# A change to a kernel

A Trainium2 kernel in raw Bass. Each change is traced through the code before it is run; then its result is given, and at the end why.

## The inputs

From the reference program:

~~~python
D_MODEL = 1024
BATCH = 1
SEQ = 128
DEPTH = 1
DEC_BATCH = 1
DEC_SEQ = 256
PAST_LEN = 128
GRID_W = 64
EPS = 1e-6
DA_HEADS = 4
DA_DH = 64
DA_WIDTH = DA_HEADS * 2 * DA_DH
ROPE_BASE = 10000.0
ROPE_F = DA_DH // 4
Q_BLOCK = 128
DN_HEADS = 4
DN_DK = 128
DN_DV = 128
DN_WIDTH = DN_HEADS * DN_DV
DN_CONV = 5
DN_CONV_CH = 2 * DN_HEADS * DN_DK + DN_WIDTH
DN_CHUNK = 64
MIX_WIDTH = DA_WIDTH + DN_WIDTH
IN_SIZES = (DA_WIDTH, DA_WIDTH, DA_WIDTH, DN_HEADS * DN_DK, DN_HEADS * DN_DK, DN_WIDTH, DN_WIDTH, 2 * DN_HEADS, 2 * DN_HEADS)
IN_WIDTH = sum(IN_SIZES)
IN_OFFSETS = tuple(int(o) for o in np.cumsum(IN_SIZES)[:-1])
PEER_HEADS = 8
PEER_DK = 256
N_KEYS = 128
N_EXPERTS = N_KEYS * N_KEYS
PEER_TOPK = 16
kernel_name = 'hybrid_diffattn_gdn_peer_diffusion_step'
~~~

The reference program's inputs, by name, type and shape:

~~~text
x_prompt: float32 [1, 128, 1024]
x_sample: float32 [1, 256, 1024]
cache_k: float32 [1, 1, 128, 8, 64]
cache_v: float32 [1, 1, 128, 4, 128]
state_fwd: float32 [1, 1, 4, 128, 128]
state_bwd: float32 [1, 1, 4, 128, 128]
c: float32 [1, 1024]
c_ctx: float32 [1024]
w_mod: float32 [1, 1024, 6144]
b_mod: float32 [1, 6144]
norm_attn: float32 [1, 1024]
norm_ffn: float32 [1, 1024]
w_in: float32 [1, 1024, 3600]
conv_w: float32 [1, 5, 1536]
a_log: float32 [1, 2, 4]
dt_bias: float32 [1, 2, 4]
dn_norm: float32 [1, 128]
lambda_q1: float32 [1, 64]
lambda_k1: float32 [1, 64]
lambda_q2: float32 [1, 64]
lambda_k2: float32 [1, 64]
subln: float32 [1, 128]
w_out: float32 [1, 1024, 1024]
w_pq: float32 [1, 1024, 2048]
sub_keys: float32 [1, 8, 2, 128, 128]
expert_u: float32 [1, 16384, 1024]
expert_v: float32 [1, 16384, 1024]
norm_out: float32 [1024]
~~~

## The kernel

This version passes the check below. Parts that the changes do not touch are left out, as marked.

~~~python
import numpy as np
import concourse.bass as bass
from concourse import mybir
from contextlib import ExitStack
P = 128
D = 1024
KD = D // P
NT = 3
T = NT * P
DA_H, DA_DH = 4, 64
DN_H = 4
PEER_H, NKEY, TOPK = 8, 128, 16
SLOTS = PEER_H * TOPK
# ... lines 14 to 47 left out
CHUNKS = ([("mod", m, 0) for m in range(4)] + [("dn", 0, 0), ("dn", 1, 0), ("da", 0, 0), ("dn", 2, 0), ("da", 1, 0), ("da", 2, 0)]
          + [("z", 0, 0)]
          + [("mod", m, 0) for m in range(4, 10)]
          + [("out", 0, 0), ("out", 1, 0)] + [("pq", i, 0) for i in range(2)] + [("dn", i, 1) for i in range(3)]
          + [("pq", i, 0) for i in (2, 3)] + [("mod", 10, 0), ("mod", 11, 0)]
# ... lines 53 to 57 left out
RING_OF = [n % 3 if n < LEAD else (n - LEAD) % 2 for n in range(len(CHUNKS))]
BACK = [max([m for m in range(n) if RING_OF[m] == RING_OF[n]], default=None) for n in range(len(CHUNKS))]
THIRD = max(n for n in range(LEAD) if RING_OF[n] == 2)
PAIRS = [[(0, 0), (0, 1)], [(1, 0), (2, 1)], [(2, 0), (1, 1)]]
PAIR_OF = {td: n for n, pair in enumerate(PAIRS) for td in pair}
ROWS = 12
SCRATCH = 8192
STAGES = [(32, [8, 9, 10, 11, 21, 22, 23, 24, 25, 26]), (56, [8, 9, 10, 11, 20, 21, 22, 23, 24, 25, 26]), (64, [8, 9, 10, 11, 20, 25, 26]), (152, [8, 9, 10, 11, 12, 13, 14, 15, 16, 17, 18, 19, 20, 25, 26]), (160, [8, 9, 10, 11, 20, 25, 26]), (208, [4, 5, 6, 7, 8, 9, 10, 11, 20, 25, 26]), (768, [0, 1, 2, 3, 4, 5, 6, 7, 8, 9, 10, 11, 20, 25, 26])]
QUADS = 4
HALF = SLOTS // 2
QUARTER = HALF // 2
BATCHES = HALF // QUADS
FILLS = BATCHES // 4
HALVES = [(0, 0), (0, 1), (1, 0)]
SUMS0 = len(HALVES) * BATCHES
EXTRA0 = ROWS + 13
# ... lines 74 to 83 stand in the diff
def joined(t, n):
    if (t, n) not in SUMS:
        return "gu", t, n
    return ("gw" if t == 1 or n < SLOTS - LAST else "gx", t, n)
def gather_order():
    out = []
    for t, a in HALVES:
        out += [("gu", t, HALF * a + n) for n in range(HALF)]
        out += [("gv", t, a, b, j) for b in range(BATCHES) for j in range(QUADS)]
    out += [("gw", 1, n) for n in range(HALF, SLOTS)] + [("gw", 2, n) for n in range(SLOTS - LAST)]
    return out + [(kind, 2, n) for kind in ("gx", "gy") for n in range(SLOTS - LAST, SLOTS)]
GATHERS = gather_order()
PLACE = {g: n for n, g in enumerate(GATHERS)}
def row_homes():
# ... lines 98 to 104 stand in the diff
        homes = WIDE if g[0] in ("gw", "gx") else [homes for until, homes in STAGES if n < until][0]
        def free_at(slot):
            if last[slot] < 0 and WIDE0 <= slot < WIDE0 + 6:
                return max(last[2 * (slot - WIDE0)], last[2 * (slot - WIDE0) + 1])
            return last[slot]
        slot = min(homes, key=free_at)
        uses[slot] += 1
        under = [slot]
        if last[slot] < 0 and WIDE0 <= slot < WIDE0 + 6:
            under = [2 * (slot - WIDE0), 2 * (slot - WIDE0) + 1]
        out[g] = (slot, 16 * uses[slot], [GATHERS[last[u]] for u in under if last[u] >= 0])
        last[slot] = n
    return out
HOMES = row_homes()
LAST_OF = {HOMES[g][0]: g for g in GATHERS if HOMES[g][0] in range(ROWS, ROWS + 8)}
def row_slot(gather):
    return HOMES[gather][:2]
OPS_ROWS = [g for g in GATHERS if HOMES[g][0] in range(ROWS + 9, EXTRA0)]
def row_user(gather):
    return {"gu": ("dot",) + gather[1:], "gv": ("v_batch",) + gather[1:4], "gw": ("v_slot",) + gather[1:], "gx": ("v_slot",) + gather[1:], "gy": ("v_slot",) + gather[1:]}[gather[0]]
class Counts:
    def __init__(self):
        self.at = {}
# ... lines 128 to 136 left out
    def at(self, *key):
        return self.sem, self.counts.at.get((self.name,) + key, 1)
ENGINES = ("PE", "DVE", "ACT", "POOL")
ORDERS = {
    "PE": """
warm.0:2 mod.0 mod_turn.0 warm.2 mod.1 mod_turn.1 warm.3 mod.2 mod_turn.2 warm.4 mod.3 x_turn.0.0 mod_turn.3
channels.0.0 channels.1.0 x_turn.0.1 channels.2.0 channels.3.0 channels.4.0 x_turn.0.2 channels.5.0 c_turn.0.0
channels.6.0 c_turn.1.0 token.0.0 c_turn.2.0 c_turn.3.0 channels.7.0 channels.8.0 c_turn.4.0 c_turn.5.0 channels.9.0
c_turn.6.0 channels.10.0 channels.11.0 c_turn.7.0 gate_in c_turn.8.0 c_turn.9.0 gate_rest token.1.0 c_turn.10.0
c_turn.11.0 token.2.0 decay qk_turn.0 dn_decay.0.1 dn_decay.0.0 token.3.0 dn_scores.0.0:2 mod.4:6 dn_t.0.0.0 da_turn.0
mod_turn.5 dn_p.0.0.1 score.0.0 mod.6 dn_t.0.1.0 score.0.1 dn_p.0.1.1 a_turn.0.0 dn_t.0.0.1 dn_t.0.1.1 value.0.0
dn_p.0.1.2 score.0.2 mod.7 dn_t.0.1.2 dn_p.0.0.2 dn_p.0.1.3 dn_t.0.0.2 a_turn.0.1 dn_p.0.0.3 value.0.1 score.0.3
dn_t.0.0.3 dn_t.0.1.3 dn_p.0.0.4 dn_p.0.1.4 a_turn.0.2 dn_t.0.0.4 value.0.2 dn_t.0.1.4 a_turn.0.3 dn_p.0.0.5
dn_p.0.1.5 dn_t.0.0.5 dn_p.0.0.6 dn_t.0.1.5 dn_p.0.1.6 value.0.3 dn_t.0.0.6 dn_t.0.1.6 dn_v.0.0:2 dn_o.0.0:2 mod.8:10
dn_s.0.0 gate.0.0.0 warm.5 o_turn.0 mod_turn.9 gate.0.0.1 w_out.0.0:2 w_out_rest.0.0:2 warm.6 x_turn.1.0 dn_s.0.1
query.0.0 query_rest.0.0 h_turn.0 key_score.0.0 query.1.0 query_rest.1.0 channels.0.1 channels.1.1 channels.2.1
channels.3.1 key_score.1.0 channels.4.1 c_turn.0.1 channels.5.1 c_turn.1.1 channels.6.1 c_turn.2.1 channels.7.1
c_turn.3.1 channels.8.1 c_turn.4.1 channels.9.1 c_turn.5.1 c_turn.6.1 channels.10.1 c_turn.7.1 channels.11.1 query.2.0
query_rest.2.0 c_turn.8.1 key_score.2.0 query.3.0 query_rest.3.0 key_score.3.0 c_turn.9.1 c_turn.10.1 c_turn.11.1
expert_rows.0.0 mod.10 qk_turn.2 mod.11 mod_turn.11 dn_decay.2.1 dn_scores.2.1 token.0.1 dn_t.2.1.0 token.0.2
dn_p.2.1.1 dn_t.2.1.1 dn_p.2.1.2 dn_t.2.1.2 dn_p.2.1.3 dn_t.2.1.3 dn_p.2.1.4 dn_t.2.1.4 dn_p.2.1.5 qk_turn.1
dn_t.2.1.5 dn_p.2.1.6 dn_decay.1.0 token.1.1:3 token.2.1:3 token.3.1:3 dn_t.2.1.6 dn_w.2.1 dn_v.2.1 dn_scores.1.0
dn_o.2.1 coef.0.0 dn_t.1.0.0 v_batch.0.0.0 dn_p.1.0.1 v_batch.0.0.1:3 da_turn.1 dn_t.1.0.1 da_turn.2 v_batch.0.0.3
dn_p.1.0.2 dn_s.2.1 expert_rows.0.1 score.1.0 v_batch.0.0.4 dn_t.1.0.2 score.1.1 v_batch.0.0.5 a_turn.1.0 dn_p.1.0.3
value.1.0 dn_decay.1.1 v_batch.0.0.6 dn_scores.1.1 dn_t.1.0.3 a_turn.1.1 score.1.2 dn_p.1.0.4 v_batch.0.0.7 gate.0.1.0
value.1.1 dn_t.1.0.4 score.1.3 v_batch.0.0.8 dn_p.1.0.5 a_turn.1.2 dn_t.1.0.5 dn_p.1.0.6 v_batch.0.0.9 dn_t.1.0.6
value.1.2 dn_t.1.1.0 dn_w.1.0 v_batch.0.0.10 dn_v.1.0 a_turn.1.3 dn_p.1.1.1 value.1.3 v_batch.0.0.11 dn_o.1.0 dn_s.1.0
dn_t.1.1.1 score.2.0 dn_decay.2.0 v_batch.0.0.12 dn_p.1.1.2 dn_scores.2.0 dn_t.1.1.2 v_batch.0.0.13 a_turn.2.0
dn_p.1.1.3 dn_t.2.0.0 score.2.1 v_batch.0.0.14 value.2.0 dn_t.1.1.3 score.2.2 v_batch.0.0.15 dn_p.1.1.4 a_turn.2.1
dn_p.2.0.1 value.2.1 dn_t.1.1.4 dn_p.1.1.5 score.2.3 a_turn.2.2 dn_t.2.0.1 dn_p.2.0.2 dn_t.1.1.5 value.2.2 dn_p.1.1.6
dn_t.2.0.2 gate.0.1.1 dn_t.1.1.6 dn_p.2.0.3 dn_w.1.1 dn_v.1.1 dn_t.2.0.3 dn_o.1.1 a_turn.2.3 dn_p.2.0.4 value.2.3
dn_t.2.0.4 dn_p.2.0.5 o_turn.1 dn_t.2.0.5 dn_p.2.0.6 w_out.1.0 w_out_rest.1.0 dn_t.2.0.6 w_out.1.1 dn_w.2.0
w_out_rest.1.1 dn_v.2.0 dn_o.2.0 x_turn.1.1 h_turn.1 o_turn.2 w_out.2.0 w_out_rest.2.0 w_out.2.1 w_out_rest.2.1
query.0.1 query_rest.0.1 coef.0.1 v_batch.0.1.0 key_score.0.1 v_batch.0.1.1 query.1.1 query_rest.1.1 v_batch.0.1.2:5
x_turn.1.2 query.0.2 v_batch.0.1.5 query_rest.0.2 key_score.0.2 key_score.1.1 query.1.2 v_batch.0.1.6:8 gate.1.0.0:2
# ... lines 172 to 178 stand in the diff
channels.5.0 modulate channels.6.0 channels.7.0 channels.8.0 channels.9.0 channels.10.0 channels.11.0 gate_in decay
dn_scale.0.1 dn_scale.0.0 dn_decay.0.1 dn_decay.0.0 dn_scores.0.0 dn_p.0.0.0 dn_scores.0.1 dn_tt.0.0.0 dn_p.0.1.0
mod_turn.5 expo.0.0 dn_p.0.0.1 diff.0.0 dn_tt.0.1.0 expo.0.1 dn_p.0.1.1 diff.0.1 dn_tt.0.0.1 dn_tt.0.1.1 dn_p.0.1.2
expo.0.2 dn_tt.0.1.2 dn_p.0.0.2 diff.0.2 dn_p.0.1.3 dn_tt.0.0.2 dn_p.0.0.3 expo.0.3 dn_tt.0.0.3 dn_tt.0.1.3 diff.0.3
dn_p.0.0.4 dn_p.0.1.4 dn_full.0.0:2 dn_p.0.0.5 dn_p.0.1.5 dn_p.0.0.6 dn_p.0.1.6 head_norm.0.0 dn_o.0.0:2 head_norm.0.1
gate.0.0.0 dn_s.0.0 z_gate.0 gate.0.0.1 resid.0.0 mod_turn.9 scales.1 resid.0.1 norm.1.0 dn_s.0.1 top_key.0.0
pair_sums.0.0.0 top_pair.0.0.0 places.0.0.0 channels.0.1 chosen.0.0.0.0:2 experts.0.0.0 channels.1.1 channels.2.1
channels.3.1 top_key.1.0 channels.4.1 channels.5.1 channels.6.1 pair_sums.0.0.1 top_pair.0.0.1 dot.0.0:2 channels.7.1
dot.0.2 channels.8.1 channels.9.1 channels.10.1 places.0.0.1 channels.11.1 dot.0.3 chosen.0.0.1.0:2 experts.0.0.1
key_norm dot.0.4:6 top_key.2.0 key_scale.1 dn_scale.1.0 key_scale.2 dn_scale.2.1 expert_rows.0.0 dot.0.6:10
slot_gates.0.0 mod_turn.11 dot.0.10 dn_decay.2.1 dn_qg.2.1 dot.0.11 dn_scores.2.1 dn_p.2.1.0 dot.0.12:14
pair_sums.0.1.0 dot.0.14:16 top_key.3.0 dn_p.2.1.1 rope.1.0 dot.0.16 dn_p.2.1.2 dot.0.17:20 dn_p.2.1.3 dot.0.20:23
dn_p.2.1.4 dot.0.23:26 dn_p.2.1.5 dot.0.26:30 dn_p.2.1.6 dot.0.30:42 pair_sums.0.1.1 dot.0.42:44 top_pair.0.1.0
dn_decay.1.0 dot.0.44:54 top_pair.0.1.1 dot.0.54:58 places.0.1.0 chosen.0.1.0.0 dot.0.58:60 places.0.1.1 dot.0.60:64
dn_scores.1.0 dn_p.1.0.0 coef.0.0 rope.2.0 chosen.0.1.1.0 dn_o.2.1 dn_p.1.0.1 rope.1.1 rope.2.1 chosen.0.1.0.1
experts.0.1.0 chosen.0.1.1.1 experts.0.1.1 slot_gates.0.1 dn_p.1.0.2 dn_s.2.1 expert_rows.0.1 expo.1.0 diff.1.0
expo.1.1 diff.1.1 dn_scale.1.1 dn_p.1.0.3 dn_decay.1.1 dn_qg.1.1 dn_scores.1.1 expo.1.2 dn_qg.1.0 gate.0.1.0
dn_p.1.0.4 expo.1.3 diff.1.2 dn_p.1.0.5:7 diff.1.3 dn_p.1.1.0:2 head_norm.1.0 dn_o.1.0 dn_s.1.0 gate.0.1.1
# ... lines 197 to 202 left out
places.1.0.0 top_key.1.1 gate.1.0.0:2 pair_sums.1.0.1 chosen.1.0.0.0 top_key.1.2 top_pair.1.0.1 chosen.1.0.0.1
places.1.0.1 chosen.1.0.1.0:2 experts.1.0.0 top_key.2.1 pair_sums.1.1.0 top_pair.1.1.0 dot.1.0:4 experts.1.0.1
dot.1.4:8 top_key.0.2 dot.1.8:11 take.0 dot.1.11:18 places.1.1.0 dot.1.18 chosen.1.1.0.0 dot.1.19:22 slot_gates.1.0
pair_sums.2.0.1 dot.1.22:36 top_pair.2.0.1 dot.1.36:52 expert_rows.1.0 dot.1.52:64 coef.1.0 top_key.3.1
pair_sums.1.1.1 top_pair.1.1.1 places.1.1.1 chosen.1.1.1.0:2 gate.1.1.0 experts.1.1.1 chosen.1.1.0.1 experts.1.1.0
dot.1.64:67 pair_sums.2.0.0 top_pair.2.0.0 dot.1.67 slot_gates.1.1 dot.1.68 places.2.0.1 spread.1 spread.0 top_key.2.2
dot.1.69:71 spread.2 dot.1.71:73 spread.3 places.2.0.0 dot.1.73:75 spread.4 dot.1.75:77 spread.5 chosen.2.0.1.0
dot.1.77:79 top_key.3.2 spread.6 dot.1.79:81 spread.7 dot.1.81:83 spread.8 dot.1.83:85 spread.9 dot.1.85
chosen.2.0.1.1 dot.1.86 spread.10 chosen.2.0.0.0:2 experts.2.0.0 dot.1.87:90 spread.11 dot.1.90 spread.12 dot.1.91:93
spread.13 dot.1.93:95 spread.14 dot.1.95:97 spread.15 dot.1.97:99 gate.1.1.1 experts.2.0.1 slot_gates.2.0 spread.16
dot.1.99 pair_sums.2.1.0 dot.1.100 spread.17 dot.1.101:103 spread.18 dot.1.103:105 spread.19 dot.1.105:107 spread.20
dot.1.107:109 spread.21 dot.1.109:111 top_pair.2.1.0 spread.22 dot.1.111:113 spread.23 dot.1.113:115 spread.24
pair_sums.2.1.1 top_pair.2.1.1 places.2.1.1 dot.1.115:117 spread.25 dot.1.117 places.2.1.0 dot.1.118 chosen.2.1.1.0
spread.26 dot.1.119:121 spread.27 dot.1.121:123 spread.28 dot.1.123:125 spread.29 dot.1.125:127 spread.30 dot.1.127
spread.31 dot.2.0 last_norm.0 dot.2.1:3 take.1 dot.2.3 spread.32:34 dot.2.4:6 spread.34 dot.2.6 chosen.2.1.0.0:2
experts.2.1.0 dot.2.7 spread.35 dot.2.8:10 chosen.2.1.1.1 experts.2.1.1 spread.36 dot.2.10:12 spread.37 dot.2.12:14
spread.38 dot.2.14:16 spread.39 dot.2.16:18 spread.40 dot.2.18:20 spread.41 dot.2.20:22 spread.42 dot.2.22:24
spread.43 dot.2.24:26 spread.44 dot.2.26:28 spread.45 dot.2.28:30 spread.46 dot.2.30:32 spread.47 dot.2.32:34
spread.48 dot.2.34:36 spread.49 dot.2.36:38 spread.50 dot.2.38:40 spread.51 dot.2.40:42 spread.52 dot.2.42:44
spread.53 dot.2.44:46 spread.54 dot.2.46:48 spread.55 dot.2.48:50 spread.56 dot.2.50:52 spread.57 dot.2.52:54
spread.58 dot.2.54:56 spread.59 dot.2.56:58 spread.60 dot.2.58:60 spread.61 dot.2.60:62 spread.62 last_norm.1
dot.2.62:64 spread.63 dot.2.64:66 slot_gates.2.1 spread.64 dot.2.66:68 spread.65 dot.2.68:70 spread.66 dot.2.70:72
spread.67 dot.2.72:74 spread.68 dot.2.74:76 spread.69 dot.2.76:78 spread.70 dot.2.78:80 spread.71 dot.2.80:82
spread.72 dot.2.82:84 spread.73 dot.2.84:86 spread.74 dot.2.86:88 spread.75 dot.2.88:90 spread.76 dot.2.90:92
# ... lines 227 to 234 stand in the diff
channels.3.0 silu.1.0 channels.4.0 x_copy.0.2 silu.2.0 channels.5.0 c_turn.0.0 silu.3.0 c_turn.1.0 silu.4.0
channels.6.0 c_turn.2.0 silu.5.0 token.0.0 c_turn.3.0 channels.7.0 channels.8.0 silu.6.0 c_turn.4.0 silu.7.0
c_turn.5.0 c_turn.6.0 silu.8.0 channels.9.0 silu.9.0 channels.10.0 channels.11.0 c_turn.7.0 gate_copy c_turn.8.0
c_turn.9.0 silu.10.0 silu.11.0 gate_in token.1.0 c_turn.10.0 c_turn.11.0 token.2.0 decay qk_turn.0 dn_decay.0.1
dn_decay.0.0 token.3.0 mod.5 da_turn.0 expo.0.0 diff.0.0 expo.0.1 a_copy.0.0 dn_t.0.0.1 dn_t.0.1.1 v_copy.0.0 expo.0.2
diff.0.1 dn_t.0.1.2 dn_t.0.0.2 a_copy.0.1 v_copy.0.1 diff.0.2 expo.0.3 dn_t.0.0.3 dn_t.0.1.3 a_copy.0.2 v_copy.0.2
diff.0.3 a_copy.0.3 dn_t.0.0.5 dn_t.0.1.5 dn_t.0.0.6 v_copy.0.3 dn_t.0.1.6 dn_v.0.0:2 head_norm.0.0:2 mod.9 gate.0.0.0
o_copy.0 gate.0.0.1 norm.1.0 x_copy.1.0 q_copy.0.0 s_copy.0.0 h_copy.0 q_copy.1.0 channels.0.1 silu.0.1 channels.1.1
channels.2.1 channels.3.1 s_copy.1.0 places.0.0.0 silu.1.1 silu.2.1 c_turn.0.1 channels.4.1 channels.5.1 silu.3.1
channels.6.1 c_turn.1.1 silu.4.1 channels.7.1 c_turn.2.1 c_turn.3.1 c_turn.4.1 silu.5.1 channels.8.1 silu.6.1
c_turn.5.1 silu.7.1 channels.9.1 c_turn.6.1 c_turn.7.1 silu.8.1 channels.10.1 channels.11.1 q_copy.2.0 silu.9.1
key_norm silu.10.1 s_copy.2.0 c_turn.8.1 q_copy.3.0 s_copy.3.0 silu.11.1 c_turn.9.1 c_turn.10.1 c_turn.11.1 qk_turn.2
places.0.0.1 mod.11 dn_decay.2.1 dn_t.2.1.0 token.0.2 token.0.1 dn_t.2.1.1:5 qk_turn.1 dn_t.2.1.5 dn_vb.2.1 dn_kd.2.1
dn_decay.1.0 token.1.2 token.2.1 token.1.1 dn_vb.1.0 token.3.2 dn_t.2.1.6 token.3.1 token.2.2 dn_w.2.1 dn_v.2.1
dn_vb.1.1 coef.0.0 fill.0.0.0:2 places.0.1.1 dn_t.1.0.0 da_turn.1:3 dn_t.1.0.1 places.0.1.0 expo.1.0 diff.1.0
dn_t.1.0.2 expo.1.1 a_copy.1.0 v_copy.1.0 diff.1.1 dn_decay.1.1 dn_t.1.0.3 a_copy.1.1 fill.0.0.2 expo.1.2 gate.0.1.0
v_copy.1.1 dn_t.1.0.4 diff.1.2 fill.0.0.3 expo.1.3 dn_t.1.0.5 a_copy.1.2 dn_t.1.0.6 dn_t.1.1.0 v_copy.1.2 diff.1.3
dn_w.1.0 a_copy.1.3 dn_kd.1.0 dn_v.1.0 v_copy.1.3 head_norm.1.0 dn_t.1.1.1 expo.2.0 dn_decay.2.0 diff.2.0 dn_t.1.1.2
a_copy.2.0 dn_t.2.0.0 expo.2.1 v_copy.2.0 dn_t.1.1.3 diff.2.1 expo.2.2 a_copy.2.1 v_copy.2.1 diff.2.2 dn_t.1.1.4
expo.2.3 a_copy.2.2 dn_t.2.0.1 dn_t.1.1.5 v_copy.2.2 diff.2.3 dn_t.2.0.2 gate.0.1.1 dn_t.1.1.6 dn_w.1.1 dn_v.1.1
dn_t.2.0.3 a_copy.2.3 head_norm.1.1 dn_t.2.0.4 v_copy.2.3 o_copy.1 dn_t.2.0.5 dn_vb.2.0 dn_t.2.0.6 dn_w.2.0 dn_v.2.0
norm.1.1 x_copy.1.1 head_norm.2.0:2 o_copy.2 h_copy.1 q_copy.0.1 coef.0.1 fill.0.1.0:2 norm.1.2 s_copy.0.1 x_copy.1.2
q_copy.0.2 q_copy.1.1 s_copy.1.1 s_copy.0.2 gate.1.0.0:2 q_copy.2.1 fill.0.1.3 q_copy.1.2 s_copy.1.2 fill.0.1.2
# ... lines 258 to 264 stand in the diff
gv.0.0.0.0:4 gv.0.0.1.0:4 gv.0.0.2.0:4 gv.0.0.3.0:4 gv.0.0.4.0:4 gv.0.0.5.0:4 gv.0.0.6.0:4 gv.0.0.7.0:4 gv.0.0.8.0:4
gv.0.0.9.0:4 gv.0.0.10.0:4 gv.0.0.11.0:4 gv.0.0.12.0:4 gv.0.0.13.0:4 gv.0.0.14.0:4 gv.0.0.15.0:4 gu.0.64:128
gv.0.1.0.0:4 gv.0.1.1.0:4 gv.0.1.2.0:4 gv.0.1.3.0:4 gv.0.1.4.0:4 gv.0.1.5.0:4 gv.0.1.6.0:4 gv.0.1.7.0:4 gv.0.1.8.0:4
# ... lines 268 to 274 stand in the diff
    out = []
    for word in ORDERS[engine].split():
        name, *at = word.split(".")
        *at, span = [*at, ""] if not at else at
        first, _, end = span.partition(":")
        where = tuple(int(i) for i in at)
        if not span:
            out.append((name,))
        else:
            out += [(name,) + where + (n,) for n in range(int(first), int(end or int(first) + 1))]
    return out
def wring_rows(n):
    return [slot for slot in range(ROWS + 4 * RING_OF[n], ROWS + 4 * RING_OF[n] + 4) if slot in LAST_OF]
def has_state(t, d):
    return t > 0
def updates_state(t, d):
    return t != (1, 2)[1 - d]
def program(nc, counts, x, cst, msk, par, wch, wba, kcT, vc, s0, subk, eu, ev, euv, nout,
# ... lines 293 to 296 left out
    with ctx:
# ... lines 298 to 322 left out
        xs = sb("xs", [P, NT, D])
        hT = sb("hT", [P, NT, KD, P])
        tok = sb("tok", [P, NT, 1536])
        h2 = tok[:, :, 0:D]
        gate = sb("gate", [P, 2, D])
# ... lines 328 to 333 left out
        xo = sb("xo", [P, 2, D])
        ocat, oT = xo[:, 0, :], xo[:, 1, :]
        sq = sb("sq", [P, 512])
        small = sb("small", [P, 414])
# ... lines 338 to 347 left out
        extra = sb("extra", [P, 2 * D])
        big = sb("big", [P, ROWS * D])
        rows = big[:, :].rearrange("p (s w) -> p s w", w=D)
# ... lines 351 to 355 left out
        third = [big[:, 9 * D:12 * D].rearrange("p (k c) -> p k c", c=CH), tok[:, 2, 0:2 * CH].rearrange("p (k c) -> p k c", c=CH)]
# ... lines 357 to 366 left out
        def qk(t):
            home = gate[:, 2 - t, :] if t else big[:, 8192:9216]
# ... lines 369 to 390 left out
        idx = [sb("idx", [P, SLOTS], i32)] + [K[:, C_NBF + P * i:C_NBF + P * (i + 1)].bitcast(i32) for i in range(2)]
        gates = [Q[:, Q_LAM + P * i:Q_LAM + P * (i + 1)] for i in (0, 1, 0)]
        rowT = [sb(f"rowT{i}", [P, P], i32) for i in range(2)]
        coef = [sb("coef", [P, SLOTS]), K[:, C_COS:C_COS + P]]
        cs = W[1][:, 0:304].rearrange("p (k c) -> p k c", k=KD)
        cT = [tok[:, 0, 1024 + HALF * i:1024 + HALF * i + HALF] for i in range(2)]
# ... lines 397 to 403 left out
        def row(slot):
            if slot >= WIDE0:
                m = 2 * D * ((slot - WIDE0) % 6)
                return (big if slot < WIDE0 + 6 else wflat)[:, m:m + 2 * D]
            if slot == ROWS + 8:
                return hT[:, 0].rearrange("p k n -> p (k n)")
            if slot >= EXTRA0:
                return extra[:, (slot - EXTRA0) * D:(slot - EXTRA0 + 1) * D]
            if slot > ROWS + 8:
                return ops[:, (slot - ROWS - 9) * D:(slot - ROWS - 8) * D]
            return rows[:, slot, :] if slot < ROWS else wflat[:, (slot - ROWS) * D:(slot - ROWS + 1) * D]
        def spread_at(n):
            m = n % SPREADS
            return W[m // 4][:, P * (m % 4):P * (m % 4) + P]
# ... lines 418 to 424 left out
        ssq, rst = sm(6), sm(6)
# ... lines 426 to 430 left out
        lamv, lam = sm(4), sm(2)
# ... lines 432 to 434 left out
        fhalf = sm(2)
# ... lines 436 to 439 left out
        hnow = pbank("hnow", D)
        bank += [None, None] + [pbank(f"bank{i}") for i in range(RING0, RING0 + RINGN)]
        acc = bank[0:2]
# ... lines 443 to 474 left out
        rows_in = [sem(f"rows_in{r}") for r in range(WIDE0 + 10)]
        dot_ready, vsum_done = sem("dot_ready"), sem("vsum_done")
        on_scale, dn_normed, ocat_att, sub_ready, rz_ready, diag_ready = [
            signal(n) for n in ("on_scale", "dn_normed", "ocat_att", "sub_ready", "rz_ready", "diag_ready")]
        h_now, rstd, xn2_ready, spread_ready, slot_gelu = signal("h_now"), signal("rstd"), signal("xn2_ready"), signal("spread_ready"), signal("slot_gelu")
# ... lines 480 to 506 left out
        def used_up(gather):
            if gather[0] == "gu":
                return dot_ready, SLOTS * gather[1] + gather[2] + 1
            if gather[0] == "gv":
                return vsum_done, BATCHES * (2 * gather[1] + gather[2]) + gather[3] + 1
            return vsum_done, SUMS0 + SUMS[gather[1:]] + 1
        block = ctx.enter_context(nc.Block())
        STEPS = {e: steps_of(e) for e in ENGINES}
        last_use = {("mod", m, 0): ("mod", m) for m in range(12)}
# ... lines 516 to 519 left out
        def run(engine, parts):
            for step in STEPS[engine]:
                parts[step[0]](*step[1:])
# ... lines 523 to 578 left out
        def _(pool):
# ... lines 580 to 622 left out
            def row_free(gather):
# ... lines 624 to 634 left out
                elif slot in range(ROWS + 9, EXTRA0):
                    pool.wait_ge(*product.at("av", 0, 3))
                elif slot in range(ROWS, EXTRA0):
                    pool.wait_ge(*product.at("pq", 3, 0))
                    pool.wait_ge(*product.at("h2", 0, 1))
                    if slot < ROWS + 8:
# ... lines 641 to 644 left out
                elif slot in range(9, ROWS):
                    pool.wait_ge(*product.at(*last_use[CHUNKS[THIRD]]))
            def u_rows(t, n):
# ... lines 648 to 653 left out
                slot, _ = row_slot(("gu", t, n))
                row_free(("gu", t, n))
                nc.gpsimd.indirect_dma_start(row(slot), None, eu,
                                             bass.IndirectOffsetOnAxis(ap=idx[t][:, n:n + 1], axis=0)
                                             ).then_inc(rows_in[slot], 16)
            def v_rows(t, a, b, j):
                if (b, j) == (0, 0):
                    pool.wait_ge(*rowT_ready.at(t, a))
                slot, _ = row_slot(("gv", t, a, b, j))
                row_free(("gv", t, a, b, j))
                n = HALF * a + BATCHES * j + b
                nc.gpsimd.indirect_dma_start(row(slot), None, ev,
                                             bass.IndirectOffsetOnAxis(ap=rowT[t][:, n:n + 1], axis=0)
                                             ).then_inc(rows_in[slot], 16)
            def wide_rows(t, n):
                if n % QUARTER == 0:
                    pool.wait_ge(*idx_ready.at(t, n // QUARTER))
                slot, _ = row_slot(("gw", t, n))
                row_free(("gw", t, n))
                nc.gpsimd.indirect_dma_start(row(slot), None, euv,
                                             bass.IndirectOffsetOnAxis(ap=idx[t][:, n:n + 1], axis=0)
                                             ).then_inc(rows_in[slot], 16)
            def tail_u_rows(t, n):
                slot, _ = row_slot(("gx", t, n))
                row_free(("gx", t, n))
                nc.gpsimd.indirect_dma_start(row(slot)[:, 0:D], None, eu,
                                             bass.IndirectOffsetOnAxis(ap=idx[t][:, n:n + 1], axis=0)
                                             ).then_inc(rows_in[slot], 16)
            def tail_v_rows(t, n):
                slot, _ = row_slot(("gx", t, n))
                nc.gpsimd.indirect_dma_start(row(slot)[:, D:2 * D], None, ev,
                                             bass.IndirectOffsetOnAxis(ap=idx[t][:, n:n + 1], axis=0)
                                             ).then_inc(rows_in[row_slot(("gy", t, n))[0]], 16)
            run("POOL", {"gx": tail_u_rows, "gy": tail_v_rows, "gw": wide_rows, "pads": pads_again, "token": token, "dn_scale": dn_scale, "dn_decay": dn_decay, "dn_w": dn_w,
                 "first_states": first_states, "gu": u_rows, "gv": v_rows})
        @block.scalar
        def _(act):
# ... lines 691 to 700 left out
            def norm(w, t):
# ... lines 702 to 710 left out
                nc.scalar.activation(rst[:, c], ssq[:, c], ACT.Sqrt).then_inc(*rstd_out.next(w, t))
                if w:
                    act.wait_ge(*rstd.at(w, t))
                    nc.scalar.activation(xo[:, 0, :], xs[:, t, :], ACT.Copy, scale=rst[:, c]).then_inc(*xn2_ready.next(t))
            def mod(m):
                job = ("mod", m)
# ... lines 717 to 719 left out
                if len(MOD_SETS[SET_OF[m]]) > 1:
                    nc.scalar.activation(mrow[m][:, :], acc[SET_OF[m] % 2][:, :], ACT.Copy).then_inc(*mrow_ready.next(m))
# ... lines 722 to 744 left out
            def channels(b, u):
# ... lines 746 to 764 left out
            def c_turn(c, u):
# ... lines 766 to 774 left out
            def key_norm():
                act.wait_ge(*knorm_in.at(1))
                nc.scalar.activation(rnk[:, 8:24], ssk[:, 8:24], ACT.Sqrt).then_inc(*knorm_out.next(1))
            def gate_copy():
                evac(brow, ("bT",), brow_ready, (), n=T)
            def gate_in():
# ... lines 781 to 785 left out
                nc.scalar.activation(rnk[:, 0:8], ssk[:, 0:8], ACT.Sqrt).then_inc(*knorm_out.next(0))
# ... lines 787 to 816 left out
            def gate_rows(w, v, h):
# ... lines 818 to 824 left out
                evac(gate[:, v, h * 512:(h + 1) * 512], ("gate", w, v, h), gate_ready, (w, v, h))
            def lam_step():
                act.wait_ge(*lam_in.at())
                nc.scalar.activation(lamv[:, 2:4], lamv[:, 0:2], ACT.Exp).then_inc(*lam_exp.next())
# ... lines 829 to 913 left out
            def head_norm(t, g):
# ... lines 915 to 918 left out
                nc.scalar.activation(obr, ob, ACT.Sqrt).then_inc(*on_out.next(t, g))
# ... lines 920 to 940 left out
            def h_load(t):
                act.wait_ge(dot_ready, SLOTS * t)
# ... lines 943 to 956 left out
            def exponentials(t, hh, q):
                act.wait_ge(*gx_in.at(t, hh, q))
                g = gex[t][:, HALF * hh + QUARTER * q:HALF * hh + QUARTER * q + QUARTER]
                nc.scalar.activation(g, g, ACT.Exp).then_inc(*gx_out.next(t, hh, q))
            def coefficients(t, a):
                c = coef[t % 2][:, HALF * a:HALF * a + HALF]
                act.wait_ge(dot_ready, SLOTS * t + HALF * a + HALF)
# ... lines 964 to 968 left out
            def gelu(b):
                t, *two = TWOS[b]
                c = coef[t % 2][:, two[0]:two[-1] + 1]
                act.wait_ge(dot_ready, SLOTS * t + two[-1] + 1)
                nc.scalar.activation(c, c, ACT.Gelu).then_inc(*slot_gelu.next(b))
            def fill(t, a, g):
                n = FILLS * (2 * t + a) + g
                if n < 2:
                    act.wait_ge(*w_clear.at(1))
                else:
                    act.wait_ge(vsum_done, 4 * (n - 1))
                    nc.scalar.activation(w_pairs(n, 8 * ((n - 2) % FILLS)), w_pairs(n, 2), ACT.Copy
                                         ).then_inc(*w_wiped.next(n))
                    act.wait_ge(*w_wiped.at(n))
                act.wait_ge(*coef_ready.at(t, a))
                for u in range(2):
                    src = cT[a][64 * u:64 * u + 64, :].rearrange("p (j b) -> p b j", j=QUADS)[:, 4 * g:4 * g + 4, :]
# ... lines 986 to 991 stand in the diff
                    nc.scalar.activation(extra[:, s], xs[:, t, s], ACT.Square, accum_out=fhalf[:, h:h + 1]
                                         ).then_inc(*fin_out.next("sum", h))
            def last_root(t):
                act.wait_ge(*fin_in.at(t))
                nc.scalar.activation(fr, fss, ACT.Sqrt).then_inc(*fin_out.next(t))
                if t == NT - 1:
                    act.wait_ge(*y_ready.at("scale"))
                    act.wait_ge(*y_ready.at("weighted", 1))
                    nc.scalar.activation(xs[:, t, 512:D], xo[:, 0, 512:D], ACT.Copy, scale=fr).then_inc(*fin_out.next("scaled"))
            run("ACT", {"gate_copy": gate_copy, "key_norm": key_norm, "norm": norm, "mod": mod, "modulate": modulate, "x_copy": x_copy, "channels": channels, "silu": silu, "c_turn": c_turn,
                 "gate_in": gate_in, "decay": decay, "qk_turn": qk_turn, "token": token, "da_turn": da_turn,
                 "gate": gate_rows, "lam": lam_step, "dn_decay": dn_decay, "dn_vb": dn_vb, "dn_kd": dn_kd, "dn_w": dn_w, "dn_t": dn_t, "dn_v": dn_v, "expo": expo, "diff": diagonals, "v_copy": v_copy,
                 "a_copy": a_copy, "head_norm": head_norm, "o_copy": o_copy, "h_copy": h_copy, "h_load": h_load, "q_copy": q_copy,
                 "s_copy": s_copy, "places": exponentials, "coef": coefficients, "gelu": gelu, "fill": fill, "half_sums": half_sums, "last_norm": last_root})
        @block.tensor
        def _(pe):
# ... lines 1008 to 1019 left out
            def mm(out, lhsT, rhs, first=True, last=True):
                return nc.tensor.matmul(out, lhsT, rhs, start=first, stop=last)
# ... lines 1022 to 1026 left out
            def warm(n):
                if n == 0:
                    pe.wait_ge(consts_in, 16)
                b = begin("warm", n)
                for i in range(8):
                    ins = mm(b[:, P * (i % 4):P * (i % 4) + P], ident, ident)
                end(ins, "warm", n)
            def mod(m):
                if m == 0:
                    pe.wait_ge(*c_silu.at())
                pe.wait_ge(*chunk_here("mod", m, 0))
                ms = MOD_SETS[SET_OF[m]]
                n = ms.index(m)
                b = begin("mod", m) if len(ms) == 1 else acc[SET_OF[m] % 2]
                w = chunk("mod", m, 0)
# ... lines 1042 to 1045 left out
                end(ins, "mod", m)
            def mod_turn(m):
# ... lines 1048 to 1052 left out
                for i in range(4):
                    ins = mm(b[:, v * i:v * i + v], mrow[m][:, i * P:(i + 1) * P], sel[:, 0:v])
                end(ins, "modT", m)
            def x_turn(w, t):
# ... lines 1057 to 1061 left out
            def channels(c, u):
# ... lines 1063 to 1069 left out
                for k in range(KD):
                    ins = mm(b[:, COLS[u]].rearrange("p (t n) -> p t n", n=P), w[k][:, o:o + P],
                             hT[:, PARTS[u][0]:PARTS[u][-1] + 1, k, :], k == 0, k == KD - 1)
                end(ins, "chT", c, u)
            def c_turn(c, u):
# ... lines 1075 to 1080 left out
            def gate_in():
# ... lines 1082 to 1086 left out
                for k in range(KD):
                    o = 32 * (k % 4)
                    ins = mm(b[o:o + 32, 0:T].rearrange("p (t n) -> p t n", n=P), wb[:, k, :], hT[:, :, k, :], k < 4, k >= 4)
                end(ins, "bT")
            def gate_rest():
                pe.wait_ge(*brow_ready.at())
                for t in range(NT):
                    b = begin("ba", t)
                    end(mm(b[:, 0:16], brow[:, t * P:(t + 1) * P], sel), "ba", t)
            def decay():
                pe.wait_ge(*g_ready.at())
                for t in range(NT):
                    b = begin("gc", t)
                    for d in range(2):
                        ins = mm(b[:, 4 * d:4 * d + 4], tri[d], gg[:, t, 4 * d:4 * d + 4])
# ... lines 1102 to 1106 left out
            def token(c, t):
# ... lines 1108 to 1110 left out
                for k in range(KD):
                    ins = mm(b[:, :], hT[:, t, k, :], chunk(*kind)[k], k == 0, k == KD - 1)
# ... lines 1113 to 1120 left out
            def gate_rows(w, v, h):
                pe.wait_ge(*gateb.at(w, v, h))
                turn(sq[:, :], "gate", w, v, h)
            def per_head(job, terms):
                b = begin(*job)
                for h in range(4):
                    s = slice(h * P, (h + 1) * P)
                    for i, (l, r) in enumerate(terms):
                        ins = mm(b[:, s], l[:, s], r[:, s], i == 0, i == len(terms) - 1)
                end(ins, *job)
            def dn_decay(t, d):
# ... lines 1132 to 1134 left out
                for h in range(4):
                    ins = mm(b[:, h * P:(h + 1) * P], LT[pi][d][:, h * P:(h + 1) * P], tri[d])
# ... lines 1137 to 1147 left out
            def per_block(job, l, r):
                b = begin(*job)
                for h in range(4):
                    c = slice(h * SB, (h + 1) * SB)
                    for o in range(0, P, TB):
                        q = slice(o, o + TB)
                        ins = mm(b[q, c], l[q, h * P + o:h * P + o + TB], r[q, c] if r is not fold else r[q, :])
# ... lines 1155 to 1215 left out
            def score(t, h):
# ... lines 1217 to 1222 left out
                for m in range(2):
                    b = begin("sc", t, 2 * h + m)
                    s = slice(64 * m, 64 * m + 64)
                    ins = mm(b[:, 0:nk], qTa[s, h, t * P:(t + 1) * P], kTa[s, h, ko:ko + nk])
                    end(ins, "sc", t, 2 * h + m)
            def a_turn(t, h):
# ... lines 1229 to 1231 left out
                for j in range(1 if t == 0 else 3):
                    for m in range(2):
                        ins = mm(b[:, j * P:(j + 1) * P], E[:, h % 2, m, j * P:(j + 1) * P], diag[:, m, :], m == 0, m == 1)
                end(ins, "aT", t, h)
            def value(t, h):
# ... lines 1237 to 1241 left out
                for j, v in enumerate(vals):
                    ins = mm(b[:, 0:P], aT[:, j * P:(j + 1) * P], v, j == 0, j == len(vals) - 1)
# ... lines 1244 to 1249 left out
            def w_out(t, h):
# ... lines 1251 to 1254 left out
                for k in range(KD // 2):
                    mm(b[:, :], oT[:, k * P:(k + 1) * P], chunk(*name)[k], k == 0, False)
            def w_out_rest(t, h):
                b = ps("wo", t, h)
                for k in range(KD // 2, KD):
                    ins = mm(b[:, :], oT[:, k * P:(k + 1) * P], chunk("out", h, min(t, 1))[k], False, k == KD - 1)
# ... lines 1261 to 1265 left out
            def query(i, t):
# ... lines 1267 to 1271 left out
                for j in range(2):
                    for k in range(KD):
                        mm(b[:, j * P:(j + 1) * P], w[k][:, j * P:(j + 1) * P], hT[:, t, k, :], k == 0, k == KD - 1)
            def query_rest(i, t):
                w, b = chunk("pq", i, min(t, 1)), ps("pq", i, t)
                for j in range(2, 4):
                    for k in range(KD):
                        ins = mm(b[:, j * P:(j + 1) * P], w[k][:, j * P:(j + 1) * P], hT[:, t, k, :],
                                 k == 0, k == KD - 1)
                end(ins, "pq", i, t)
            def key_score(i, t):
# ... lines 1283 to 1286 left out
                for j in range(4):
                    ins = mm(b[:, j * P:(j + 1) * P], q[:, j * P:(j + 1) * P], subkeys(i, min(t, 1))[:, j * P:(j + 1) * P])
# ... lines 1289 to 1296 left out
            def v_batch(t, a, b):
# ... lines 1298 to 1300 left out
                    pe.wait_ge(*filled.at(t, a, b // 4))
                w = W[(FILLS * (2 * t + a) + b // 4) % 2]
                for j in range(QUADS):
                    pe.wait_ge(rows_in[row_slot(("gv", t, a, b, j))[0]], row_slot(("gv", t, a, b, j))[1])
                for h in range(2):
                    for j in range(QUADS):
                        o = 32 * (QUADS * (b % 4) + j)
                        slot, _ = row_slot(("gv", t, a, b, j))
                        ins = mm(acc[h][32 * j:32 * j + 32, :], w[:, o:o + 32], row(slot)[:, h * 512:h * 512 + 512],
                                 (a, b) == (0, 0), (t, a, b) == (0, 1, BATCHES - 1))
                ins.then_inc(vsum_done, 1)
            def v_slot(t, n):
                if (t, n) == (2, 0):
                    pe.wait_ge(*acc_read.at(1))
                slot, _ = row_slot(joined(t, n))
                landed, count = row_slot(("gw" if joined(t, n)[0] == "gw" else "gy", t, n))
# ... lines 1317 to 1327 stand in the diff
                 "o_turn": o_turn, "w_out": w_out, "h_turn": h_turn, "query": query, "query_rest": query_rest, "w_out_rest": w_out_rest, "key_score": key_score,
                 "expert_rows": expert_rows, "coef": coefficients, "v_batch": v_batch})
        @block.vector
        def _(dve):
            link = linker(dve, dve_step)
            V = nc.vector
            H = PEER_H // 2
            sq_reader = []
            V.memset(W[0][:, :], 0.0)
            V.memset(W[1][:, :], 0.0).then_inc(*w_clear.next(0))
            dve.wait_ge(consts_in, 16)
            V.tensor_copy(ident16[:, :], ident).then_inc(*ident16_ready.next())
            def sq_free():
                if sq_reader:
                    dve.wait_ge(*product.at(*sq_reader.pop()))
            def norm(w, t):
                c = slice(3 * w + t, 3 * w + t + 1)
                dve.wait_ge(*squares.at(w, t))
                V.tensor_scalar(ssq[:, c], ssq[:, c], 1.0 / D, EPS, ALU.mult, ALU.add).then_inc(*rstd_in.next(w, t))
                dve.wait_ge(*rstd_out.at(w, t))
                V.reciprocal(rst[:, c], rst[:, c]).then_inc(*rstd.next(w, t))
# ... lines 1349 to 1353 left out
                V.tensor_scalar(xo[:, 0, :], xs[:, t, :], rst[:, c], None, ALU.mult).then_inc(*xn_ready.next(w, t))
            def mod_turn(m):
# ... lines 1356 to 1380 left out
            def channels(b, u):
# ... lines 1382 to 1399 left out
            def gate_in():
# ... lines 1401 to 1439 left out
            def gate_rows(w, v, h):
# ... lines 1441 to 1445 left out
                sq_reader.append(("gate", w, v, h))
            def lam_step():
                L = [Q[:, Q_LAM + 64 * i:Q_LAM + 64 * (i + 1)] for i in range(4)]
                sq_free()
                V.tensor_tensor_reduce(sq[:, 0:64], L[0], L[1], 1.0, 0.0, ALU.mult, ALU.add, lamv[:, 0:1])
                V.tensor_tensor_reduce(sq[:, 64:128], L[2], L[3], 1.0, 0.0, ALU.mult, ALU.add, lamv[:, 1:2]
# ... lines 1452 to 1454 left out
                link(V.tensor_scalar(lam[:, 0:1], lamv[:, 3:4], lamv[:, 2:3], -LAM_INIT, ALU.subtract, ALU.add))
# ... lines 1456 to 1620 left out
            def resid(t, h):
# ... lines 1622 to 1626 left out
                V.tensor_tensor(sq[:, :], ps("wo", t, h)[:, :], gate[:, v, s], ALU.mult
# ... lines 1628 to 1664 left out
            def slots(hh, q, base=0):
                first = base + HALF * hh + QUARTER * q
# ... lines 1667 to 1670 left out
            def places(t, hh, q):
# ... lines 1672 to 1682 left out
                row, colm = pair_of(sv[t], hh, q)
                part = pair_of(e01[t], hh, q)[0]
                V.tensor_scalar(row, block, -1.0, 0.0, ALU.add, ALU.max)
# ... lines 1686 to 1688 left out
                V.tensor_tensor(row, row, sv2[t][:, s], ALU.add)
# ... lines 1690 to 1706 left out
            def slot_gates(t, hh):
                c = slice(HALF * hh, HALF * hh + HALF)
# ... lines 1709 to 1717 left out
            def expert_rows(t, a):
                job = ("rowT", t, a)
                dve.wait_ge(*product.at(*job))
                for u in range(2):
                    ins = V.tensor_copy(rowT[t][64 * u:64 * u + 64, HALF * a:HALF * a + HALF], ps(*job)[64 * u:64 * u + 64, u:P:2])
                ins.then_inc(*reads(rowT_ready, (t, a), *job))
            def dot(t, n):
                if n == 0:
                    dve.wait_ge(*(h_now.at(t) if t else h2_ready.at(0, 1)))
                slot, count = row_slot(joined(t, n))
                dve.wait_ge(rows_in[slot], count)
                u = row(slot)[:, 0:D]
                V.tensor_tensor_reduce(u, u, hnow[:, :], 1.0, 0.0, ALU.mult, ALU.add,
                                       coef[t % 2][:, n:n + 1]).then_inc(dot_ready, 1)
            def coefficients(t, a):
                if (t, a) == (0, 0):
                    dve.wait_ge(*product.at("mod", 11))
# ... lines 1735 to 1742 left out
                V.tensor_tensor(twice[:, :, :], rep(coef[t % 2][:, HALF * a:HALF * a + HALF], 2),
                                rep(gates[t][:, HALF * a:HALF * a + HALF], 2), ALU.mult).then_inc(*coef_in.next(t, a))
            def spread(b):
                t, *two = TWOS[b]
                dve.wait_ge(vsum_done, SUMS0 + max(SUMS[t, two[-1]] + 1 - SPREADS, 0))
                dve.wait_ge(*slot_gelu.at(b))
                for n in two:
                    ins = V.scalar_tensor_tensor(out=spread_at(SUMS[t, n]), in0=ident, scalar=coef[t % 2][:, n:n + 1],
                                                 in1=gates[t][:, n:n + 1].to_broadcast([P, P]), op0=ALU.mult, op1=ALU.mult)
                ins.then_inc(*spread_ready.next(b))
            def take(t):
                v = min(t, 1)
                dve.wait_ge(*gate_ready.at(1, v, 1))
                if t == NT - 1:
                    for h in range(2):
                        s = slice(h * 512, (h + 1) * 512)
                        if h:
                            dve.wait_ge(vsum_done, SUMS0 + HALF + SLOTS)
                        else:
                            dve.wait_ge(*product.at("half"))
                        link(V.tensor_tensor(sq[:, :], acc[h][:, :], gate[:, v, s], ALU.mult))
# ... lines 1764 to 1766 left out
                dve.wait_ge(vsum_done, SUMS0 + HALF if t else 2 * BATCHES)
                sq_free()
                for h in range(2):
                    s = slice(h * 512, (h + 1) * 512)
                    ins = V.tensor_tensor(sq[:, :], acc[h][:, :], gate[:, v, s], ALU.mult)
# ... lines 1772 to 1777 left out
            def last_norm(t):
                if t == 0:
                    dve.wait_ge(nout_in, 16)
                if t == NT - 1:
                    first, rest = xo[:, 0, 0:512], xo[:, 0, 512:D]
                    V.tensor_tensor(first, xs[:, t, 0:512], xo[:, 1, 0:512], ALU.mult).then_inc(*y_ready.next("weighted", 0))
                    dve.wait_ge(*fin_out.at("sum", 0))
                    link(V.tensor_scalar(fss, fhalf[:, 0:1], 1.0 / D, EPS, ALU.mult, ALU.add))
                    dve.wait_ge(*fin_out.at("sum", 1))
                    V.scalar_tensor_tensor(out=fss, in0=fhalf[:, 1:2], scalar=1.0 / D, in1=fss, op0=ALU.mult, op1=ALU.add
                                           ).then_inc(*fin_in.next(t))
                    V.tensor_tensor(rest, xs[:, t, 512:D], xo[:, 1, 512:D], ALU.mult).then_inc(*y_ready.next("weighted", 1))
# ... lines 1790 to 1795 left out
                V.tensor_scalar(fss, fss, 1.0 / D, EPS, ALU.mult, ALU.add).then_inc(*fin_in.next(t))
# ... lines 1797 to 1800 left out
            run("DVE", {"dn_qg": dn_qg, "key_norm": key_norm, "norm": norm, "mod_turn": mod_turn, "modulate": modulate, "scales": scales, "channels": channels, "gate_in": gate_in,
                 "decay": decay, "key_scale": key_scale, "rope": rope, "gate": gate_rows, "lam": lam_step, "dn_scale": dn_scale, "dn_decay": dn_decay,
# ... lines 1803 to 1805 left out
                 "places": places, "chosen": chosen, "experts": experts, "slot_gates": slot_gates,
                 "expert_rows": expert_rows, "dot": dot, "coef": coefficients, "spread": spread, "take": take, "last_norm": last_norm})
_NAMES = ["x", "cst", "msk", "par", "wch", "wba", "kcT", "vc", "s0", "subk", "eu", "ev", "euv", "nout"]
_OUTS = [("y", (NT, P, D)), ("o_ck", (P, 512)), ("o_cv", (P, 512)), ("o_sf", (P, 512)), ("o_sb", (P, 512))]
# ... lines 1810 to 1818 left out
    at = np.stack([n // GRID_W, n % GRID_W], -1).astype(np.float32)
# ... lines 1820 to 1840 left out
def _layout(a):
# ... lines 1842 to 1859 left out
    mats = {"mod": a["w_mod"][0], "da": w_in[:, 0:1536], "dn": w_in[:, 1536:3072], "z": w_in[:, 3072:3584],
# ... lines 1861 to 1864 left out
    x = np.concatenate([a["x_prompt"][0], a["x_sample"][0]], 0).reshape(NT, P, D).transpose(1, 0, 2)
# ... lines 1866 to 1876 left out
def kernel(**inputs):
# ... lines 1878 to 1880 left out
    data = {k: np.ascontiguousarray(v) for k, v in _layout(a).items()}
# ... lines 1882 to 1890 left out
    y = got["y"].reshape(T, D)
    def state(s):
        return s.reshape(P, DN_H, P).transpose(1, 0, 2).reshape(1, 1, DN_H, P, P)
    return (y[:P].reshape(1, P, D), y[P:].reshape(1, 2 * P, D), got["o_ck"].reshape(1, 1, P, 2 * DA_H, DA_DH),
            got["o_cv"].reshape(1, 1, P, DA_H, 2 * DA_DH), state(got["o_sf"]), state(got["o_sb"]))
~~~

## The check

Each version is built for the chip and then run in the instruction-level simulator with its race detector on. The run must end, and the outputs must be finite and agree with the reference within bounds. A version can fail by a data race, a semaphore race, a deadlock, NaN or inf, wrong values, a read of memory that it has not written, or a refusal by the build. The simulator fills memory that was never written with NaN and refuses most reads of bytes that still belong to an earlier tile.

## Change 1, to the kernel above

~~~diff
--- before.py
+++ after.py
@@ -74,10 +74,11 @@
 WIDE0 = EXTRA0 + 2
 WIDE = range(WIDE0, WIDE0 + 10)
 SPREADS = 8
-LAST = 2
+LAST = 3
+LAST_LANDS = [ROWS + 8, EXTRA0, EXTRA0 + 1]
 RING0, RINGN = 4, 4
-TWOS = ([(1, n, n + 1) for n in range(HALF, SLOTS, 2)] + [(2, n, n + 1) for n in range(0, SLOTS - LAST, 2)]
-        + [(2, n) for n in range(SLOTS - LAST, SLOTS)])
+TWOS = ([(1, n, n + 1) for n in range(HALF, SLOTS, 2)] + [(2, n, n + 1) for n in range(0, SLOTS - 4, 2)]
+        + [(2, n) for n in range(SLOTS - 4, SLOTS)])
 TWO_OF = {(two[0], n): b for b, two in enumerate(TWOS) for n in two[1:]}
 SUMS = {tn: m for m, tn in enumerate((two[0], n) for two in TWOS for n in two[1:])}
 SUM_OF = {m: tn for tn, m in SUMS.items()}
@@ -98,7 +99,7 @@
     out, uses, last = {}, [0] * (WIDE0 + 10), [-1] * (WIDE0 + 10)
     for n, g in enumerate(GATHERS):
         if g[0] == "gy":
-            slot = EXTRA0 + g[2] - SLOTS + LAST
+            slot = LAST_LANDS[g[2] - SLOTS + LAST]
             uses[slot] += 1
             out[g] = (slot, 16 * uses[slot], [])
             continue
@@ -172,7 +173,7 @@
 query.2.1 query_rest.2.1 query_rest.1.2 h_turn.2 key_score.1.2 v_batch.0.1.8:11 key_score.2.1 query.2.2 query_rest.2.2
 v_batch.0.1.11:15 expert_rows.1.0 v_batch.0.1.15 coef.1.0 v_batch.1.0.0:3 query.3.1 v_batch.1.0.3:5 query_rest.3.1
 v_batch.1.0.5 key_score.2.2 v_batch.1.0.6 key_score.3.1 v_batch.1.0.7 query.3.2 query_rest.3.2 v_batch.1.0.8:14
-key_score.3.2 v_batch.1.0.14:16 v_slot.1.64:77 gate.1.1.0 v_slot.1.77:110 gate.1.1.1 v_slot.1.110:128 v_slot.2.0:128
+key_score.3.2 v_batch.1.0.14:16 v_slot.1.64:77 gate.1.1.0 v_slot.1.77:110 gate.1.1.1 v_slot.1.110:128 v_slot.2.0:126 v_last.2
 """,
     "DVE": """
 norm.0.0 mod_turn.0:4 scales.0 norm.0.1 channels.0.0 norm.0.2 lam channels.1.0 channels.2.0 channels.3.0 channels.4.0
@@ -227,8 +228,8 @@
 spread.77 dot.2.92:94 spread.78 dot.2.94:96 spread.79 dot.2.96:98 spread.80 dot.2.98:100 spread.81 dot.2.100:102
 spread.82 dot.2.102:104 spread.83 dot.2.104:106 spread.84 dot.2.106:108 spread.85 dot.2.108:110 spread.86
 dot.2.110:112 spread.87 dot.2.112:114 spread.88 dot.2.114:116 spread.89 dot.2.116:118 spread.90 dot.2.118:120
-spread.91 dot.2.120:122 spread.92 dot.2.122:124 spread.93 dot.2.124:126 spread.94 dot.2.126 spread.95 dot.2.127
-spread.96 take.2 last_norm.2
+spread.91 dot.2.120:122 spread.92 dot.2.122:124 spread.93 dot.2.124:126 spread.94
+dot.2.126 spread.95 dot.2.127 spread.96:98 take.2 last_norm.2
 """,
     "ACT": """
 norm.0.0 mod.0:4 x_copy.0.0 modulate norm.0.1 channels.0.0 channels.1.0 x_copy.0.1 norm.0.2 lam channels.2.0 silu.0.0
@@ -258,7 +259,7 @@
 places.1.0.0 h_copy.2 q_copy.2.2 places.1.0.1 s_copy.2.1 h_load.1 coef.1.0 fill.1.0.0 fill.1.0.2 fill.1.0.1 q_copy.3.1
 s_copy.2.2 fill.1.0.3 q_copy.3.2 s_copy.3.1 places.1.1.1 places.1.1.0 s_copy.3.2 gelu.1 gelu.0 gelu.2:7 places.2.0.0
 gelu.7:13 places.2.0.1 gelu.13:21 gate.1.1.0 gelu.21:28 gate.1.1.1 gelu.28:31 places.2.1.1 h_load.2 gelu.31
-last_norm.0 gelu.32:59 places.2.1.0 gelu.59:63 last_norm.1 gelu.63:97 half_sums.2 last_norm.2
+last_norm.0 gelu.32:59 places.2.1.0 gelu.59:63 last_norm.1 gelu.63:98 half_sums.2 last_norm.2
 """,
     "POOL": """
 dn_scale.0.1 token.2.0 dn_scale.0.0 dn_decay.0.0 dn_w.0.0 dn_decay.0.1 dn_w.0.1 first_states pads.1 gu.0.0:64
@@ -268,7 +269,7 @@
 gv.0.1.9.0:4 gv.0.1.10.0:4 gv.0.1.11.0:4 gv.0.1.12.0:4 gv.0.1.13.0:4 gv.0.1.14.0:4 gv.0.1.15.0:4 gu.1.0:64
 gv.1.0.0.0:4 gv.1.0.1.0:4 gv.1.0.2.0:4 gv.1.0.3.0:4 gv.1.0.4.0:4 gv.1.0.5.0:4 gv.1.0.6.0:4 gv.1.0.7.0:4 gv.1.0.8.0:4
 gv.1.0.9.0:4 gv.1.0.10.0:4 gv.1.0.11.0:4 gv.1.0.12.0:4 gv.1.0.13.0:4 gv.1.0.14.0:4 gv.1.0.15.0:4 gw.1.64:128
-gw.2.0:126 gx.2.126:128 gy.2.126:128
+gw.2.0:125 gx.2.125:128 gy.2.125:128
 """,
 }
 def steps_of(engine):
@@ -986,6 +987,7 @@
                     ins = nc.scalar.activation(w_entries(n, u), src, ACT.Copy)
                 ins.then_inc(*filled.next(t, a, g))
             def half_sums(t):
+                nc.scalar.activation(fhalf[:, 1:2], fhalf[:, 0:1], ACT.Sqrt)
                 for h in range(2):
                     s = slice(512 * h, 512 * h + 512)
                     act.wait_ge(*y_ready.at("taken", h))
@@ -1317,11 +1319,22 @@
                 pe.wait_ge(rows_in[landed], count)
                 pe.wait_ge(*spread_ready.at(TWO_OF[t, n]))
                 for h in range(2):
-                    ins = mm(acc[h][:, :], spread_at(SUMS[t, n]), row(slot)[:, D + 512 * h:D + 512 * h + 512], (t, n) == (2, 0), n == SLOTS - 1)
-                    if (t, n, h) == (2, SLOTS - 1, 0):
+                    ins = mm(acc[h][:, :], spread_at(SUMS[t, n]), row(slot)[:, D + 512 * h:D + 512 * h + 512], (t, n) == (2, 0), (t, n) == (1, SLOTS - 1))
+                ins.then_inc(vsum_done, 1)
+            def v_last(t):
+                ends = (SLOTS - 2, SLOTS - 1)
+                for h in range(2):
+                    for n in ends:
+                        if h == 0:
+                            pe.wait_ge(rows_in[row_slot(("gy", t, n))[0]], row_slot(("gy", t, n))[1])
+                            pe.wait_ge(*spread_ready.at(TWO_OF[t, n]))
+                        at = row(row_slot(("gx", t, n))[0])
+                        ins = mm(acc[h][:, :], spread_at(SUMS[t, n]), at[:, D + 512 * h:D + 512 * h + 512], False, n == SLOTS - 1)
+                        if h:
+                            ins.then_inc(vsum_done, 1)
+                    if h == 0:
                         ins.then_inc(*product.next("half"))
-                ins.then_inc(vsum_done, 1)
-            run("PE", {"warm": warm, "v_slot": v_slot, "gate_rest": gate_rest, "mod": mod, "mod_turn": mod_turn, "x_turn": x_turn, "channels": channels, "c_turn": c_turn, "gate_in": gate_in,
+            run("PE", {"warm": warm, "v_last": v_last, "v_slot": v_slot, "gate_rest": gate_rest, "mod": mod, "mod_turn": mod_turn, "x_turn": x_turn, "channels": channels, "c_turn": c_turn, "gate_in": gate_in,
                  "decay": decay, "qk_turn": qk_turn, "token": token, "da_turn": da_turn, "gate": gate_rows,
                  "dn_decay": dn_decay, "dn_scores": dn_scores, "dn_p": dn_p, "dn_t": dn_t, "dn_w": dn_w,
                  "dn_v": dn_v, "dn_o": dn_o, "dn_s": dn_s, "score": score, "a_turn": a_turn, "value": value,
~~~

### Trace

1. Hunks in order.
 - Constants: LAST goes from 2 to 3, LAST_LANDS = [20, 25, 26] is new, and TWOS keeps pairs of t = 2 only below 124 and has four singles. TWO_OF and SUMS follow.
 - row_homes: the "gy" landing semaphore comes from LAST_LANDS.
 - PE order: `v_slot.2.0:126 v_last.2`.
 - DVE order: the tail becomes `spread.96:98`.
 - ACT order: `gelu.63:98`.
 - POOL order: `gw.2.0:125 gx.2.125:128 gy.2.125:128`.
 - half_sums: a new Sqrt ACTIVATE reads fhalf column 0 and writes column 1.
 - PE: v_slot loses the "half" branch and changes its stop flag. v_last is new and uses acc[0], acc[1], rows_in, spread_ready, product "half" and vsum_done.

2. Constants. ROWS = 12 gives EXTRA0 = 25, WIDE0 = 27 and WIDE = 27..36. SLOTS = 128, HALF = 64, BATCHES = 16, SUMS0 = 48. TWOS holds 32 pairs for t = 1 (b 0..31), 62 pairs for t = 2 (b 32..93), and singles b = 94..97 for n = 124..127. That is 98 entries, and `gelu.63:98` and `spread.96:98` both end at 97. SUMS stays consecutive: (1, 64) is 0, (2, 0) is 64, (2, 127) is 191. The numbering closes.

3. Does a spread run before its coefficients exist? DVE runs `dot.2.124:126 spread.94 dot.2.126 spread.95 dot.2.127 spread.96:98`. spread.94 is n = 124, after dot 124. spread.95 is n = 125, after dots 124..126. spread.96 and 97 are n = 126 and 127, after dot 127. gelu(94) waits dot_ready >= 256 + 125 = 381 and gelu(97) waits 384, all reached by dots issued earlier on DVE. Each spread waits `slot_gelu.at(b)`, so the gelu result is complete. No cycle arises.

4. Does the ring of eight spread tiles hold? For n = 127 the wait is vsum_done >= 48 + 192 - 8 = 232, which is the sum with index 183, n = 119. v_slot raises vsum_done for every n through 125, up to 48 + 190 = 238. The last waits for n = 126 and 127 are 231 and 232, so they need nothing from v_last. Closed.

5. Gathers. GATHERS now ends gw(2, 0..124), gx(2, 125..127), gy(2, 125..127), the same order as POOL. `joined(2, 125)` gives "gx", because 125 < SLOTS - LAST = 125 is false. v_slot(2, 125) therefore takes its row from gx and waits on "gy", landing on slot 20. Slots 126 and 127 land on 25 and 26. The V half goes to `row(slot)[:, D:2 * D]` with gx's slot, so row(20), which is hT, is not written. Only its semaphore is borrowed.

6. Can another increment meet the wait on rows_in[20]? uses[20] counts every earlier gather homed there and then one more, so v_slot waits for the full total. Earlier waits at lower values are safe if they are past before gy adds 16. Before issuing gx(2, 125), row_free must wait for the previous user of a wide slot; part of it is left out, but HOMES supplies the user and used_up a vsum_done value for a v_slot of t = 2. PE has by then executed all v_batch waits in program order, and those v_slots depend on spreads that follow the dots of t = 1, half 0. Slot 20's narrow users precede all of that. The new semaphore choice closes on the printed order, apart from the unseen part of row_free.

7. Is gy's data write safe without its own row_free? It follows gx of the same row on POOL, and gx's row_free waited for the whole slot's earlier reader. gx and gy write disjoint halves of the row and increment different semaphores. The three gx choose the least recently used of ten wide slots, so they are distinct. The indices idx[2][:, 125:128] are covered by the idx_ready wait at gw n = 96. Closed.

8. v_last. First trip h = 0, n = 126: waits rows_in[25] and spread 96, then accumulates into acc[0] with start False. For n = 127 it waits rows_in[26] and spread 97, sets stop True and increments "half". For h = 1 the same two rows go into acc[1], each adding one to vsum_done, ending at 48 + 192 = 240. take.2 waits 240 for acc[1] and "half" for acc[0]. Both banks therefore receive every n from 0 to 127, and start is set only at (2, 0).

9. Can DVE's read of acc[0] meet PE's write of acc[1] in one bank? `acc = bank[0:2]` gives two 512-column fp32 accumulators, each a full 2 KiB bank. "half" sits on the last matmul into acc[0], and TensorE matmuls complete in program order by the Trainium skill's TensorE page. The stop flag for t = 1 remains at n = 127. A start flag set elsewhere in these banks would matter, but none lies between v_slot.2.0 and v_last. Closed.

10. half_sums. The new line is `nc.scalar.activation(fhalf[:, 1:2], fhalf[:, 0:1], ACT.Sqrt)`, placed before the loop. Who has written fhalf column 0 by then? `fhalf = sm(2)` is its own piece of `small`. The printed writers are the two Square activations with `accum_out=fhalf[:, h:h + 1]`, which come after it in the same function. half_sums runs once, as `half_sums.2`, so no earlier call supplies the value. last_norm(2) on DVE only reads fhalf, after "sum".

11. Is there a clear of `small`? DVE's opening is printed and clears only W[0] and W[1]. The loads and the body of sm are partly left out, so a general clear cannot be excluded, but no printed line writes fhalf. The simulator's unwritten bytes are NaN, so Sqrt receives NaN on all partitions.

12. Would the value matter otherwise? Column 1 is overwritten by the Square at h = 1 before DVE's `fin_out.at("sum", 1)` wait passes, and column 0 is rewritten at h = 0. On hardware the instruction looks like a harmless early table load for the following Sqrt. The final numbers would be right, assuming accum_out replaces its destination. ScalarE is strict FIFO in the Trainium skill's PSUM page, so the later overwrites are issued after the Sqrt, though no wait between them covers it. The check, however, fails the read itself.

13. Operand legality: both operands are [P, 1] fp32 in SBUF, as in the existing Sqrt from fss to fr. No refusal follows.

14. Weighing. The gather, spread and matmul rework closes on counts, slots and banks. The first open fault is the Sqrt's read of fhalf[:, 0:1] before any visible write, met on every schedule when ACT reaches half_sums.2. An unseen clear of `small` is what would save that read. The forecast is a failure by reading unwritten memory, with the NaN report as the neighbouring label.

Verdict before the run: it reads memory that it has not written, or goes out of bounds (chance of passing: 27 in 100).

### Result

The version read memory that it had not written, or went out of bounds.

~~~text
RuntimeError: Attempt to read data for sbuf tensor small (id: 21) accessed memory that's uninitialized
~~~

## Trying a fix

Steps 10 and 11 of the trace already found this fault. The message names `small`, in which `fhalf = sm(2)` lies; the added Sqrt reads `fhalf[:, 0:1]` before either Square fills it. A repair can supply a written, non-negative operand; `ssq[:, 5:6]` from norm.1.2 serves, in place.

~~~diff
--- before.py
+++ after.py
@@ -988,5 +988,5 @@
                 ins.then_inc(*filled.next(t, a, g))
             def half_sums(t):
-                nc.scalar.activation(fhalf[:, 1:2], fhalf[:, 0:1], ACT.Sqrt)
+                nc.scalar.activation(ssq[:, 5:6], ssq[:, 5:6], ACT.Sqrt)
                 for h in range(2):
                     s = slice(512 * h, 512 * h + 512)
~~~

Column 5 of ssq holds a mean square plus EPS, written by DVE and already read by ACT's Sqrt in norm.1.2, so it is positive and ordered. Nothing printed needs it afterwards, and no later write overlaps the new output, unlike fhalf column 1. The Sqrt stays early and no count moves. The remaining risk is a hidden reader of ssq, or a fault in the gather and v_last rework that the first one hid. A pass is likely. Chance of passing: 85 in 100.

The patched version passed the check.

The run confirms that a written operand, with the output moved off `fhalf`, is enough for the checker; the patched version was not run on a chip. The patch cures the fault and adds no wait. It keeps the early Sqrt and the rest of the change, and gives up only the value in column 5 of `ssq`. That `fhalf` and `ssq` lie in `small`, and that ACT's norm uses DVE's column `c`, rest on left-out lines. No other printed place needs mending.

## Why change 1 failed

The stated check decides: a read like this Sqrt's of memory that was never written fails, whatever becomes of the result. Before the change, the Squares in `half_sums` wrote `fhalf` first and DVE read it only after its `fin_out` waits. On a chip, by the code, the Sqrt would take stale bytes, and the Square at `h = 1` replaces its result before DVE reads column 1.

The trace in hindsight. Step 10 decided it, and its cause is the real one. Step 11 is false in "so Sqrt receives NaN on all partitions": the simulator refused the read with an error, so no value reached the Sqrt. Its "no printed line writes fhalf" is false as worded, since the two Squares of step 10 do, only later. The doubt about an unseen clear of `small` is settled: the bytes read had not been written. Steps 6 and 7 rested partly on the left-out body of `row_free`; the patched version keeps all the gather, spread and `v_last` changes and passes, so the checker has no objection to them there. The recounts of 98 entries, 231, 232, 238 and 240 hold. No second fault showed in the gather, spread and `v_last` changes.

To carry over. When an instruction is added, even a dummy ACTIVATE that is probably there to bring in a table early, check that everything it reads has been written, by its own engine or another, and that the write is ordered before the read, even if its result is later overwritten.
